# A change to a kernel

A Trainium2 kernel in Tile. Each change is traced through the code before it is run; then its result is given, and at the end why.

## The inputs

From the reference program:

~~~python
D_MODEL = 1024
BATCH = 1
SEQ = 512
DEPTH = 1
N_META = 16
ATT_HEADS = 4
ATT_HEAD_DIM = 64
ATT_V_DIM = 2 * ATT_HEAD_DIM
REC_HEADS = 4
REC_DK = 128
REC_DV = 128
ATT_WIDTH = ATT_HEADS * ATT_V_DIM
REC_WIDTH = REC_HEADS * REC_DV
MIX_WIDTH = ATT_WIDTH + REC_WIDTH
COL_SIZES = (
    ATT_HEADS * 2 * ATT_HEAD_DIM,
    ATT_HEADS * 2 * ATT_HEAD_DIM,
    ATT_WIDTH,
    REC_HEADS * REC_DK,
    REC_HEADS * REC_DK,
    REC_WIDTH,
    REC_WIDTH,
)
IN_COLS = sum(COL_SIZES)
SPLIT_POINTS = tuple(int(v) for v in np.cumsum(COL_SIZES)[:-1])
Q_BLOCK = 128
REC_CHUNK = 64
ROPE_THETA = 10000.0
PEER_HEADS = 8
PEER_QUERY_DIM = 256
N_KEYS = 128
N_EXPERTS = N_KEYS * N_KEYS
PEER_TOPK = 16
PEER_BLOCK = 128
EPS = 1e-6
DEPTH_2 = 4
N_MIXERS = 3
EXPAND = 2
D_INNER = EXPAND * D_MODEL
POOL_WINDOWS = (2, 4, 8, 16)
N_POOL_GROUPS = len(POOL_WINDOWS)
POOL_GROUP = D_INNER // N_POOL_GROUPS
CONV_WIDTH = 3
N_HEADS = 16
QK_NOPE_DIM = 128
QK_ROPE_DIM = 64
Q_LORA_RANK = 384
def setup_inputs(seed=0):
    out = dict(first_inputs(seed))
    for name, value in second_inputs(seed + 1).items():
        if name != "x":
            out[name + "_2"] = value
    return out
def setup_inputs(seed=0):
    import zlib
    import numpy as np
    out = dict(_drawn_inputs(seed))
    spreads = {}
    factors = {'diff_lambda_k2': 4.173,
     'pool_norm_2': 2.777,
     'pool_scale_2': 3.941,
     'conv_norm_2': 2.79,
     'mla_norm_2': 8.0,
     'mla_q_norm_2': 8.0,
     'mla_kv_norm_2': 8.0,
     'final_norm_2': 2.795}
    for name, (base, spread) in spreads.items():
        noise = np.random.default_rng([zlib.crc32(name.encode()), seed]).standard_normal(out[name].shape)
        drawn = base * np.exp(spread * noise) if base else spread * noise
        out[name] = __import__('jax').numpy.asarray(drawn.astype(out[name].dtype))
    for name, factor in factors.items():
        out[name] = (out[name] * factor).astype(out[name].dtype)
    return out
~~~

## The kernel

This version passes the check below. Parts that the changes do not touch are left out, as marked.

~~~python
import math
from contextlib import ExitStack
import numpy as np
import concourse.bass as bass
import concourse.tile as tile
from concourse import mybir
from concourse._compat import with_exitstack
F32 = mybir.dt.float32
F32R = mybir.dt.float32r
F16 = mybir.dt.float16
U32 = mybir.dt.uint32
U16 = mybir.dt.uint16
I32 = mybir.dt.int32
AF = mybir.ActivationFunctionType
OP = mybir.AluOpType
AX = mybir.AxisListType
PSUM = bass.MemoryType.PSUM
DRAM = bass.MemoryType.DRAM
NM = 16
S = 512
T = NM + S
D = 1024
KT = D // 128
H1 = 4
HD = 64
NH2 = 16
EPS = 1e-6
LAM_INIT = 0.8 - 0.6 * math.exp(-0.3 * 0)
ATT_SCALE2 = (128 + 64) ** -0.5
NEG = -1e30
GSCALE = 2.0 ** 14
MAGIC = 12582912.0
SHIFT = 18.0
# ... lines 34 to 43 stand in the diff
MBUFS = 18
FEW_RATE = (1.3, 1.6, 0.3)
GB = 32
ND = 384
WINDOWS = (2, 4, 8, 16)
_c = {}
_n = 0
for _name, _w in (("cos", T), ("sin", T), ("perm", 128), ("causal", 128), ("lev", 8 * 128),
                  ("invcnt", 64), ("invf", 1)):
    _c[_name] = (_n, _w)
    _n += _w
CST_COLS = _n
_v = {}
_n = 0
for _name, _w in (("mix", 8), ("ffn", 8), ("fin", 8), ("pool0", 8), ("pool1", 8), ("conv", 8),
                  ("mla", 8), ("fin2", 8), ("ps0", 16), ("ps1", 16), ("cw", 48), ("qn", 3),
                  ("kvn", 2), ("lb", 8), ("recn", 4), ("subln", 1), ("lam", 4)):
    _v[_name] = (_n, _w)
    _n += _w
VEC_COLS = _n
NCAND = 80
@with_exitstack
def tile_model(ctx: ExitStack, tc: tile.TileContext, xT, cst, vec, pos, w_in, w_tok, w_out, w_q, subk,
               u_t, v_t, u_rows, v_rows, pw_in, pw_grp, pw_out, cw_in, cw_out, mw_in, mw_q, mw_k, mw_v, mw_out, out,
               stop=None):
    nc = tc.nc
    vector, scalar, gpsimd, tensor, sync = nc.vector, nc.scalar, nc.gpsimd, nc.tensor, nc.sync
    cp = ctx.enter_context(tc.tile_pool(name="cp", bufs=1))
    hp = ctx.enter_context(tc.tile_pool(name="hp", bufs=1))
    wp = ctx.enter_context(tc.tile_pool(name="wp", bufs=4))
    xp = ctx.enter_context(tc.tile_pool(name="xp", bufs=KT))
    np_ = ctx.enter_context(tc.tile_pool(name="np", bufs=1))
    pm = ctx.enter_context(tc.tile_pool(name="pm", bufs=8, space=PSUM))
    cs = cp.tile([128, CST_COLS - 2 * T - 8 * 128], F32, name="cs")
    vc = cp.tile([128, VEC_COLS], F32, name="vc")
# ... lines 79 to 90 left out
    h = [H[:, kt, NM:] for kt in range(KT)]
    ident = cp.tile([128, 128], F32, name="ident")
    gpsimd.memset(ident, 1.0)
    gpsimd.affine_select(ident, ident, pattern=[[-1, 128]], base=0, channel_multiplier=1,
                         compare_op=OP.is_equal, fill=0.0)
# ... lines 96 to 101 left out
    def load_x():
        for kt in range(KT):
            sync.dma_start(H[:, kt], xT[kt])
# ... lines 105 to 107 left out
    def ptile():
        return pm.tile([128, 512], F32, name="mm")
    def load_w(src, n=1024, pool=None, bufs=None):
        pool = pool or wp
        raw = wp.tile([128, 1024], F32, name="wraw", bufs=3)
        sync.dma_start(raw[:, :n], src)
        hi = pool.tile([128, 1024], F32R, name="whi", bufs=bufs)
        scalar.copy(hi[:, :n], raw[:, :n])
# ... lines 116 to 118 left out
    def mm3(ps, sh, sl, mh, ml, start, stop):
        tensor.matmul(ps, sh, mh, start=start, stop=False)
        tensor.matmul(ps, sh, ml, start=False, stop=False)
        tensor.matmul(ps, sl, mh, start=False, stop=stop)
    def mm_steps(ps, w, off, x, stride=128):
        hi, lo = w
        us = 3 * x[0][0].shape[1] / 2400.0
        for k, (xh, xl) in enumerate(x):
# ... lines 127 to 129 left out
    def mm_tile(*args, **kw):
        for _ in mm_steps(*args, **kw):
            pass
    def rstd(ss, n, scale):
        p = ss.shape[0]
        t = np_.tile([128, 32], F32, name="rs_t", bufs=2)
        vector.tensor_scalar(t[:p, :n], ss, scale, EPS, op0=OP.mult, op1=OP.add)
# ... lines 137 to 139 left out
    def bcast_cols(ps, r, c, n=4, off=0):
        for t in range(n):
            tensor.matmul(ps[:, off + t * 128:off + (t + 1) * 128],
                          r[:, c + t:c + t + 1].to_broadcast([128, 128]), ident, start=True, stop=True)
    def sumsq(tiles, scales=None, two=False):
        acc = None
        n = tiles[0].shape[1]
        for i, t in enumerate(tiles):
            sq = np_.tile([128, T], F32, name="sq", bufs=2)
            scalar.activation(sq[:, :n], t, AF.Square, scale=scales[:, i:i + 1] if scales is not None else 1.0)
# ... lines 150 to 158 left out
    def norm_r(acc, width):
        ss = ptile()
        parts = acc if isinstance(acc, tuple) else (acc,)
        for t in range(4):
            for p in parts:
                tensor.matmul(ss[:, t:t + 1], p[:, t * 128:(t + 1) * 128], ones[:, 0:1], start=p is parts[0],
                              stop=p is parts[-1])
        return rstd(ss[:, 0:4], 4, 1.0 / width)
    def spread(r):
# ... lines 168 to 170 left out
        scalar.copy(rb[:, :512], pb)
        return rb[:, :512]
    def split(x32, n=512, tagp="x", pool=None, bufs=None):
# ... lines 174 to 176 left out
        scalar.copy(hi[:, :n], x32)
        vector.tensor_sub(lo[:, :n], x32, hi[:, :n].bitcast(F32))
        return hi[:, :n], lo[:, :n]
    def split_scaled(src, wc, n=512):
        hi = xp.tile([128, T], F32R, name="xh")
        lo = xp.tile([128, T], F32R, name="xl")
        scalar.activation(hi[:, :n], src, AF.Copy, scale=wc)
        vector.scalar_tensor_tensor(lo[:, :n], src, wc, hi[:, :n].bitcast(F32), op0=OP.mult, op1=OP.subtract)
        return hi[:, :n], lo[:, :n]
    def out_steps(wsrc, parts):
        for dp in range(4):
            w = load_w(wsrc[dp])
            for e in range(2):
                ps = ptile()
                yield from mm_steps(ps, w, e * 512, parts)
                vector.tensor_tensor(h[2 * dp + e], h[2 * dp + e], ps, op=OP.add)
    def accumulate_out(wsrc, parts):
        for _ in out_steps(wsrc, parts):
            pass
    def puller(feed):
        turn = [0]
        def pull(us):
            while us > 0 and feed:
                blocked = 0
                for _ in range(len(feed)):
                    turn[0] += 1
                    g = feed[turn[0] % len(feed)]
# ... lines 204 to 218 left out
    def token_mix():
        with tc.tile_pool(name="b1", bufs=1, reuse_waits="tile") as bp:
# ... lines 221 to 224 left out
            xs = [split_scaled(H[:, kt], vcol("mix", kt), T) for kt in range(KT)]
            pre[12] = load_w(w_in[12])
            acc = sumsq([H[:, kt] for kt in range(KT)])
# ... lines 228 to 236 left out
            def small_exp(x, n):
                e = bp.tile([128, 16], F32, name="se", bufs=2)
                scalar.activation(e[:, :n], x, AF.Sigmoid)
                scalar.activation(e[:, 8:8 + n], x, AF.Sigmoid, scale=-1.0)
# ... lines 241 to 268 left out
            def finish_norm():
# ... lines 270 to 282 left out
                tensor.matmul(pb[:, 0:NM], rt[:, 0:1].to_broadcast([128, 128]), ident[:, 0:NM], start=True, stop=True)
                scalar.copy(rb[:, 0:NM], pb[:, 0:NM])
                pb = ptile()
                bcast_cols(pb, rt, 1)
                scalar.copy(rb[:, NM:], pb)
            def mm_late(*args):
                for i, us in enumerate(mm_steps(*args)):
                    if i == 4:
                        while late:
                            late.pop(0)()
                    yield us
            def proj_real(c):
                w = pre.pop(c, None) or load_w(w_in[c])
# ... lines 296 to 298 left out
            def proj_all(c):
                w = pre.pop(c, None) or load_w(w_in[c])
                res = []
                for s in range(2):
                    ps = ptile()
                    sl = slice(264 * s, 264 * (s + 1))
                    yield from mm_late(ps[:, :264], w, 0, [(a[:, sl], b[:, sl]) for a, b in xs])
                    res.append((ps[:, :264], sl))
                return res
            def proj_tok(i, v):
                ws = [load_w(w_tok[i, k2]) for k2 in range(4)]
                for t in range(5):
                    ps = ptile()
                    m = NM if t == 0 else 128
                    sl = slice(0, NM) if t == 0 else slice(NM + (t - 1) * 128, NM + t * 128)
                    for kt in range(KT):
                        hi, lo = ws[kt // 2]
                        wsl = slice((kt % 2) * 512, (kt % 2) * 512 + 512)
                        mm3(ps[:m], xs[kt][0][:, sl], xs[kt][1][:, sl], hi[:, wsl], lo[:, wsl],
                            kt == 0, kt == KT - 1)
                        yield 0.64
                    scalar.activation(v[:m, t], ps[:m], AF.Copy, scale=rt[:m, t:t + 1])
                have.add(i)
            def rec_mm(hd):
                pf = yield from proj_all(16 + hd)
                pq = yield from proj_real(12 + hd)
                return pf, pq
            def rec_start(hd, pf, pq):
# ... lines 327 to 332 left out
                silu_to(q[:, :512], pq, rb[:, NM:])
                ready.append(rec_head(hd, kf, f, q))
# ... lines 335 to 341 left out
            def rec_head(hd, kf, f, q):
# ... lines 343 to 345 left out
                tiles = [slice(NM + j * 128, NM + (j + 1) * 128) for j in range(4)]
# ... lines 347 to 350 left out
                vector.tensor_tensor(AT[:, :, :128], pd.rearrange("p (j t) -> p j t", j=4),
                                     ident[:, None, :].to_broadcast([128, 4, 128]), op=OP.mult)
# ... lines 353 to 357 left out
                while b < 512:
                    pl = ptile()
                    if b < 128:
# ... lines 361 to 363 left out
                        vector.copy_predicated(
                            AT[:, :, :128].rearrange("p j (n two b) -> p j n two b", two=2, b=b)[:, :, :, 1],
                            pairs_of(lev[:, lv, :], b)[:, None, :, 1].to_broadcast([128, 4, 64 // b, b]),
                            pl[:, :256].rearrange("p (j n b) -> p j n b", j=4, b=b))
                    elif b == 128:
# ... lines 369 to 371 left out
                        for j in (0, 2):
                            scalar.copy(AT[:, j, 128:256], pl[:, j * 64:j * 64 + 128])
                    else:
# ... lines 375 to 377 left out
                        for j in (0, 1):
                            scalar.copy(AT[:, j, 256 - 128 * j:512 - 128 * j], pl[:, j * 256:(j + 1) * 256])
# ... lines 380 to 382 left out
                    q2 = pairs_of(qv, b)[:, :, 1]
# ... lines 384 to 388 left out
                    vector.tensor_tensor(kv, kv, tp[:, :, 1:2].to_broadcast([128, n2, b]), op=OP.mult)
                    vector.tensor_tensor(q2, q2, tp[:, m:, 0:1].to_broadcast([128, n2 - m, b]), op=OP.mult)
# ... lines 391 to 399 left out
                scalar.copy(ATm, pl[:NM])
                yield
                while 1 not in have:
                    yield
                po = ptile()
                vs = slice(hd * 128, (hd + 1) * 128)
# ... lines 406 to 409 left out
            def rope(ps, sl, dst, dsl, mul_r, then=None):
# ... lines 411 to 414 left out
                else:
                    scalar.copy(raw[:, :n], ps)
# ... lines 417 to 425 left out
                late.append(rest)
            def att_proj(hd):
# ... lines 428 to 431 left out
                rope(ps, slice(NM, T), qT, slice(0, S), False, lambda: ready.append(att_head(hd, kT, qT)))
            def att_scores(kT, qT, i):
# ... lines 434 to 436 left out
                for p in range(2):
                    rows = slice(p * 64, (p + 1) * 64)
# ... lines 439 to 443 left out
                    scalar.copy(s[:, :nk - 128], ps[:, :nk - 128])
# ... lines 445 to 453 left out
                    scalar.activation(s[:, :nk], s[:, :nk], AF.Sigmoid, bias=cf[:, p:p + 1],
                                      scale=rq8[:, i:i + 1], accum_out=cf[:, 4 + p:5 + p])
                    pr.append(s)
# ... lines 457 to 463 left out
            def att_head(hd, kT, qT):
# ... lines 465 to 467 left out
                for i in range(4):
# ... lines 469 to 472 left out
                    w = ws.pop(i)
                    pt = ptile()
                    for j in range(i + 1):
                        tensor.transpose(pt[:, j * 128:(j + 1) * 128], w[:, NM + j * 128:NM + (j + 1) * 128], ident)
                    pt2 = ptile()
                    tensor.transpose(pt2[:NM, :128], w[:, :NM], ident)
                    wT = at()
                    scalar.copy(wT[:, :nk - NM], pt[:, :nk - NM])
                    wm = bp.tile([NM, 128], F32, name="wm", bufs=2)
                    scalar.copy(wm, pt2[:NM, :128])
                    yield
                    while 0 not in have:
                        yield
                    po = po or ptile()
                    vs = slice(hd * 128, (hd + 1) * 128)
                    qs = slice(i * 128, (i + 1) * 128)
# ... lines 489 to 495 left out
            def head_norm(i, po, wc):
                o = at()
                scalar.copy(o[:, :512], po)
# ... lines 499 to 519 left out
            def base():
                def throttle():
                    while len(ready) > 1:
# ... lines 523 to 542 left out
                while None in heads[4:]:
                    yield None
                parts = []
                for hd in range(4):
                    o = heads[4 + hd]
                    vector.tensor_tensor(o[:, :512], o[:, :512], rgs[hd][:, :512], op=OP.mult)
                    parts.append(split(o[:, :512]))
                yield from out_steps(w_out[1], parts)
            feed = [base()]
            pull = puller(feed)
            while feed or live or ready:
                while ready and len(live) < 3:
                    live.append(ready.pop(0))
# ... lines 556 to 563 left out
    def peer():
        with tc.tile_pool(name="ped", bufs=1, space=DRAM, reuse_waits="tile") as dp:
            hid_d = dp.tile([EARLY // 2, 128, 2, ND], F32, name="hid_d")
            g_d = dp.tile([32, 128, ND // GB, 4, GB], F32, name="g_d")
            order = list(range(EARLY // 16, 8)) + list(range(EARLY // 16))
            srcs = [u_t[e] for e in range(EARLY)]
            for gr in order:
                srcs += [u_t[e] for e in range(gr * 16, gr * 16 + 16) if e >= EARLY]
                srcs += [v_t[gr * 8 + q2, half] for half in range(2) for q2 in range(8)]
            ws = []
            def ahead():
                while srcs and len(ws) <= AHEAD:
                    ws.append(load_w(srcs.pop(0)))
            def next_w():
                ahead()
                return ws.pop(0)
            with tc.tile_pool(name="pg", bufs=1, reuse_waits="tile") as gp:
                few = Few(gp)
                with tc.tile_pool(name="pe", bufs=1, reuse_waits="tile") as bp:
                    with tc.manual_schedule():
                        xn = peer_early(bp, hid_d, g_d, ahead, next_w, few)
                with tc.tile_pool(name="pv", bufs=1, reuse_waits="tile") as bp:
                    few.more = bp
                    with tc.manual_schedule():
                        peer_late(bp, hid_d, g_d, order, next_w, xn, few)
    class Few:
        def __init__(self, gp):
            self.gp = gp
            self.xg = gp.tile([128, 1024], F32, name="xg", bufs=1)
# ... lines 593 to 599 left out
        def upto(self, n):
            while self.steps is not None and self.done < n:
# ... lines 602 to 605 left out
        def run(self):
# ... lines 607 to 609 left out
            y = gp.tile([128, 1024], F32, name="xg", bufs=1)
            rows = []
            def fetch(n):
                table, j = (u_rows, n) if n < 128 else (v_rows, n - 128)
                if self.more is not None and turn[0] % ROWS_LATE >= ROWS:
                    t = self.more.tile([128, 1024], F32, name="row", bufs=ROWS_LATE - ROWS)
                else:
                    t = gp.tile([128, 1024], F32, name="row", bufs=ROWS)
                turn[0] += self.more is not None
                gpsimd.indirect_dma_start(out=t, out_offset=None, in_=table,
                                          in_offset=bass.IndirectOffsetOnAxis(ap=self.gi[:, j:j + 1], axis=0))
                rows.append(t)
            turn = [0]
            ahead = 0
            for n in range(256):
                while ahead < min(256, n + (ROWS if self.more is None else ROWS_LATE)):
                    fetch(ahead)
                    ahead += 1
                t = rows.pop(0)
                j = n % 128
                if n < 128:
                    vector.scalar_tensor_tensor(t, t, 1.0, self.xg, op0=OP.mult, op1=OP.mult, accum_out=hid[:, j:j + 1])
                    if j % 16 == 15:
                        js = slice(j - 15, j + 1)
                        scalar.activation(act[:, js], hid[:, js], AF.Gelu)
                        vector.tensor_tensor(act[:, js], act[:, js], self.gg[:, js], op=OP.mult)
                elif j == 0:
                    vector.tensor_scalar(y, t, act[:, j:j + 1], None, op0=OP.mult)
                else:
                    vector.scalar_tensor_tensor(y, t, act[:, j:j + 1], y, op0=OP.mult, op1=OP.add)
                yield n + 1
            for q in range(2):
                ps = ptile()
                for kt in range(4):
                    c = (q * 4 + kt) * 128
                    tensor.transpose(ps[:, kt * 128:(kt + 1) * 128], y[:, c:c + 128], ident)
# ... lines 646 to 652 stand in the diff
        acc = sumsq(h)
        iotax = bp.tile([128, 128, 2], F16, name="iotax")
        gpsimd.iota(iotax, pattern=[[1, 128], [0, 2]], base=0, channel_multiplier=0,
                    allow_small_or_imprecise_dtypes=True)
        iotaa = bp.tile([128, 16, 16], F16, name="iotaa")
        gpsimd.iota(iotaa, pattern=[[1, 16], [0, 16]], base=0, channel_multiplier=0,
                    allow_small_or_imprecise_dtypes=True)
        sv = [bp.tile([128, 8, 2, 16], F32, name="sv%d" % t) for t in range(4)]
        si = [bp.tile([128, 8, 2, 16], U32, name="si%d" % t) for t in range(4)]
        def list_scores(c, q):
            ps = ptile()
            for t in range(4):
                tensor.matmul(ps[:, t * 128:(t + 1) * 128], q[:, t * 128:(t + 1) * 128], sk[:, c, :],
                              start=True, stop=True)
            def take():
                for t in (3, 0, 1, 2):
                    p = ps[:, t * 128:(t + 1) * 128]
                    v8 = sv[t][:, c // 2, c % 2]
                    i8 = si[t][:, c // 2, c % 2]
                    rep = bp.tile([128, 128], F32, name="rep", bufs=2)
                    vector.max(v8[:, 0:8], p)
                    vector.max_index(i8[:, 0:8], v8[:, 0:8], p)
                    vector.match_replace(rep, v8[:, 0:8], p, -3.0e38)
                    vector.max(v8[:, 8:16], rep)
                    vector.max_index(i8[:, 8:16], v8[:, 8:16], rep)
                    yield 1.7
# ... lines 679 to 694 stand in the diff
                c = next(side[0], None)
                if c is None:
                    side.pop(0)
                else:
                    us -= c
        rb, r = [None], [None]
        ws = list(pre)
        last = None
        for c in range(16):
            if c + 2 < 16:
                ws.append(load_w(w_q[c + 2]))
            else:
                ahead()
            if c == 5:
                r[0] = norm_r(acc, D)
            if c == 6:
                rb[0] = spread(r[0])
            ps = ptile()
            mm_tile(ps, ws.pop(0), 0, xw)
            if last is not None:
                side.append(list_scores(c - 1, last))
            last = bp.tile([128, 512], F32, name="qT", bufs=2)
            scalar.copy(last, ps)
# ... lines 718 to 727 stand in the diff
            vector.tensor_copy(sf, si[tt])
            cand = bp.tile([128, 8, NCAND], F32, name="cand", bufs=1)
            vector.tensor_tensor(cand[:, :, 0:16], svt[:, :, 0, 0:1].to_broadcast([128, 8, 16]), svt[:, :, 1, :], op=OP.add)
            vector.tensor_tensor(cand[:, :, 16:72].rearrange("p h (a b) -> p h a b", b=8),
                                 svt[:, :, 0, 1:8].rearrange("p h (a o) -> p h a o", o=1).to_broadcast([128, 8, 7, 8]),
                                 svt[:, :, 1, None, 0:8].to_broadcast([128, 8, 7, 8]), op=OP.add)
            vector.tensor_tensor(cand[:, :, 72:80], svt[:, :, 0, 8:16], svt[:, :, 1, 0:1].to_broadcast([128, 8, 8]),
                                 op=OP.add)
            yield 1.6
            tv = bp.tile([128, 8, 16], F32, name="tv", bufs=1)
            tp = bp.tile([128, 8, 16], U32, name="tp", bufs=1)
            for hd in range(8):
                rep = bp.tile([128, 128], F32, name="rep", bufs=2)
                vector.max(tv[:, hd, 0:8], cand[:, hd])
                vector.max_index(tp[:, hd, 0:8], tv[:, hd, 0:8], cand[:, hd])
                vector.match_replace(rep[:, :NCAND], tv[:, hd, 0:8], cand[:, hd], -3.0e38)
                vector.max(tv[:, hd, 8:16], rep[:, :NCAND])
                vector.max_index(tp[:, hd, 8:16], tv[:, hd, 8:16], rep[:, :NCAND])
                yield 1.5
            room = np_.tile([128, T], F32, name="acc", bufs=2)
            rci = room[:, 0:256].bitcast(U32).rearrange("p (x k) -> p x k", x=2)
            rc = np_.tile([128, T], F32, name="acc", bufs=2)[:, 0:256].rearrange("p (x k) -> p x k", x=2)
            tpv = tp.rearrange("p h k -> p (h k)")
            vector.tensor_scalar(rci[:, 0], tpv, 3, None, op0=OP.logical_shift_right)
            vector.tensor_scalar(rci[:, 1], tpv, 7, None, op0=OP.bitwise_and)
            vector.tensor_copy(rc, rci)
            e9 = room[:, 256:384]
            ab = bp.tile([128, 2, 8, 16], F16, name="ab", bufs=1)
            abv = ab.rearrange("p x h k -> p x (h k)")
            vector.scalar_tensor_tensor(e9, rc[:, 0], 9.0, rc[:, 1], op0=OP.is_equal, op1=OP.mult)
            vector.tensor_sub(rc[:, 1], rc[:, 1], e9)
            yield 1.2
            b8 = room[:, 384:512]
            vector.tensor_scalar(b8, rc[:, 0], 1.0, 8.0, op0=OP.is_equal, op1=OP.mult)
            vector.tensor_add(abv[:, 1], rc[:, 1], b8)
            vector.tensor_scalar(rc[:, 0], rc[:, 0], -1.0, 0.0, op0=OP.add, op1=OP.max)
            vector.tensor_add(abv[:, 0], rc[:, 0], e9)
            yield 0.8
            ij = bp.tile([128, 3, 128], F32, name="ij", bufs=2)
            sh4 = [128, 4, 16, 16]
            for x in range(2):
                for hh in range(2):
                    hs = slice(4 * hh, 4 * hh + 4)
                    eq = np_.tile([128, T], F32, name="rb", bufs=2)[:, :512].bitcast(F16)
                    eq = eq.rearrange("p (h a k) -> p h a k", h=4, a=16)
                    vector.tensor_tensor(eq, ab[:, x, hs, None, :].to_broadcast(sh4),
                                         iotaa[:, None, :, :].to_broadcast(sh4), op=OP.is_equal)
                    vector.tensor_tensor(eq, eq, sf[:, hs, x, :].rearrange("p h (a o) -> p h a o", o=1).to_broadcast(sh4),
                                         op=OP.mult)
                    yield 1.9
                    for n in (8, 4, 2):
                        vector.tensor_tensor(eq[:, :, :n], eq[:, :, :n], eq[:, :, n:2 * n], op=OP.add)
                    vector.tensor_tensor(ij[:, x].rearrange("p (h k) -> p h k", h=8)[:, hs], eq[:, :, 0], eq[:, :, 1],
                                         op=OP.add)
                    yield 1.2
            if tt == 3:
                exf = room[:, 256:384]
                vector.scalar_tensor_tensor(exf, ij[:, 0], 128.0, ij[:, 1], op0=OP.mult, op1=OP.add)
                vector.tensor_copy(few.gi, exf)
            gt = ij[:, 2].rearrange("p (h k) -> p h k", h=8)
            sh = [128, 8, 16]
            vector.tensor_tensor(gt, tv, tv[:, :, 0:1].to_broadcast(sh), op=OP.subtract)
            scalar.activation(gt, gt, AF.Sigmoid, bias=mshift, scale=r[0][:, tt:tt + 1])
            yield 0.5
            z = bp.tile([128, 16], F32, name="z", bufs=2)
            vector.tensor_reduce(z[:, 0:8], gt, axis=AX.X, op=OP.add)
            vector.reciprocal(z[:, 8:16], z[:, 0:8])
            if tt == 3:
                gt = few.gg.rearrange("p (h k) -> p h k", h=8)
            vector.tensor_tensor(gt, ij[:, 2].rearrange("p (h k) -> p h k", h=8),
                                 z[:, 8:16].rearrange("p (h o) -> p h o", o=1).to_broadcast(sh), op=OP.mult)
            yield 0.6
# ... lines 800 to 858 stand in the diff
            mm_tile(ps[:, :ND], next_w(), 0, xn)
            if e % 2 == 0:
                hid[0] = bp.tile([128, 2, ND], F32, name="hid", bufs=2)
            scalar.activation(hid[0][:, e % 2], ps[:, :ND], AF.Gelu)
            if e % 2:
# ... lines 864 to 880 stand in the diff
        for n, gr in enumerate(order):
            kinds += [0] * 16 if gr * 16 >= EARLY else []
            kinds += [1] * 8 + [2 if n < 7 and order[n + 1] * 16 < EARLY else 1] * 8
        share = (256 - few.done) / sum(FEW_RATE[k] for k in kinds[:-4])
        rows = [float(few.done)]
        def slot(kind):
            assert kind == kinds.pop(0)
            rows[0] += FEW_RATE[kind] * share
            few.upto(int(rows[0]))
        def weighted(srcs, g, q):
            ms = []
            for src in srcs:
                m = np_.tile([128, T], F32, name="sq", bufs=2)
                vector.tensor_tensor(m[:, :ND].rearrange("p (a b) -> p a b", b=GB),
# ... lines 895 to 913 stand in the diff
                parts = []
                for q in range(16):
                    ps = ptile()
# ... lines 917 to 934 stand in the diff
                        for dt in range(4):
# ... lines 936 to 945 stand in the diff
            parts = coming
        few.upto(10 ** 6)
    def final_norm():
        rb = ptile()
        bcast_cols(rb, norm_r(sumsq(h, two=True), D), 0)
        for kt in range(KT):
            vector.scalar_tensor_tensor(h[kt], h[kt], vcol("fin2", kt), rb, op0=OP.mult, op1=OP.mult)
    def pool_layer(L):
        with tc.tile_pool(name="pl", bufs=1, reuse_waits="tile") as bp:
            pre = [load_w(pw_in[L, c]) for c in range(2)]
            if L == 0:
                w12 = bp.tile([128, KT], F32, name="w12")
                vector.tensor_tensor(w12, vcol("fin", 0, KT), vcol("pool0", 0, KT), op=OP.mult)
            else:
                w12 = vcol("pool1", 0, KT)
            xw = [split_scaled(h[kt], w12[:, kt:kt + 1]) for kt in range(KT)]
            rb = None
            if L == 0:
                acc0 = sumsq(h)
                acc1 = bp.tile([128, 512], F32, name="acc1")
                vector.tensor_copy(acc1, acc0[:, :512])
                acc = sumsq(h, vcol("fin", 0, KT))
            else:
                acc = sumsq(h)
            def first_norm():
                ss = ptile()
                for t in range(4):
                    ts_ = slice(t * 128, (t + 1) * 128)
                    tensor.matmul(ss[:, t:t + 1], acc1[:, ts_], ones[:, 0:1], start=True, stop=True)
                    tensor.matmul(ss[:, 4 + t:5 + t], acc[:, ts_], ones[:, 0:1], start=True, stop=True)
                sc = bp.tile([128, 16], F32, name="sc")
                r1 = rstd(ss[:, 0:4], 4, 1.0 / D)
                vector.tensor_tensor(sc[:, 0:4], r1[:, 0:4], r1[:, 0:4], op=OP.mult)
                vector.tensor_tensor(sc[:, 4:8], sc[:, 0:4], ss[:, 4:8], op=OP.mult)
                r2 = rstd(sc[:, 4:8], 4, 1.0 / D)
                vector.tensor_tensor(sc[:, 8:12], r1[:, 0:4], r2[:, 0:4], op=OP.mult)
                return sc[:, 8:12], r1
            def first_apply(r1):
                rb1 = spread(r1)
                for kt in range(KT):
                    vector.scalar_tensor_tensor(h[kt], h[kt], vcol("fin", kt), rb1, op0=OP.mult, op1=OP.mult)
            def u_mm(g, c):
                wt = pre.pop(0) if pre else load_w(pw_in[L, g * 4 + c])
# ... lines 989 to 991 left out
            def u_pool(g, ps):
# ... lines 993 to 997 left out
                while k < w:
# ... lines 999 to 1013 left out
            def z_part(g, first):
                res = []
                for c in range(4):
# ... lines 1017 to 1020 left out
                    res.append(z)
                return res
            def grp_part(g, pooled, z):
                res = []
                for c2 in range(2):
                    wt = load_w(pw_grp[L, g, c2])
                    for e in range(2):
# ... lines 1028 to 1031 left out
                        res.append(split(z[c], tagp="mx", pool=bp, bufs=6))
# ... lines 1033 to 1043 left out
            for g in range(4):
                z = z_part(g, pz)
                nxt = [u_pool(g + 1, u_mm(g + 1, c)) for c in range(4)] if g < 3 else None
# ... lines 1047 to 1050 left out
                pooled = nxt
    def conv_layer():
        with tc.tile_pool(name="cl", bufs=1, reuse_waits="tile") as bp:
            pre = {c: load_w(cw_in[c]) for c in (16, 32)}
            xw = [split_scaled(h[kt], vcol("conv", kt)) for kt in range(KT)]
            acc = sumsq(h)
            rb2 = bp.tile([128, 512], F32, name="rb2")
            def proj(c):
                if c in done:
                    return done.pop(c)
                wt = pre.pop(c, None) or load_w(cw_in[c])
# ... lines 1062 to 1073 left out
            for c in range(16):
                pc = proj(16 + c)
                t1 = bp.tile([128, 512], F32, name="t1", bufs=3)
                scalar.copy(t1, pc)
# ... lines 1078 to 1083 left out
                scalar.activation(y, ch[:, NM - 2:T - 2], AF.Copy, scale=vcol("cw", c))
# ... lines 1085 to 1094 left out
                mixed.append(split(y, tagp="mx", pool=bp, bufs=7))
# ... lines 1096 to 1098 left out
    def mla_layer():
        with tc.tile_pool(name="ml", bufs=1, reuse_waits="tile") as bp:
            def tt():
                return bp.tile([128, 512], F32, name="t", bufs=16)
            pre = [load_w(mw_in[c]) for c in range(2)]
            xw = [split_scaled(h[kt], vcol("mla", kt)) for kt in range(KT)]
            acc = sumsq(h)
            def rope(src, dst):
                pr = ptile()
                tensor.matmul(pr, ccol("perm"), src, start=True, stop=True)
                t1 = np_.tile([128, T], F32, name="sq", bufs=2)[:, :512]
                vector.tensor_tensor(t1, pr, sin, op=OP.mult)
                vector.tensor_tensor(src, src, cos, op=OP.mult)
                vector.tensor_tensor(dst, src, t1, op=OP.add)
            posi = bp.tile([128, 512], I32, name="t", bufs=16)
            sync.dma_start(posi, bass.AP(tensor=pos.tensor, offset=pos.offset, ap=[[0, 128], [1, 512]]))
            ang = tt()
            vector.tensor_copy(ang, posi)
            vector.tensor_scalar(ang, ang, ccol("invf"), None, op0=OP.mult)
            kk = tt()
# ... lines 1119 to 1136 left out
            scalar.activation(cos, ang, AF.Sin, scale=-1.0, bias=sgn[:, 1:2])
            lat, lats = [], []
            pss = []
            for c in range(6):
# ... lines 1141 to 1144 left out
                wt = pre.pop(0) if pre else load_w(mw_in[c])
                ps = ptile()
                mm_tile(ps, wt, 0, xw)
                pss.append(ps)
            for ps in pss:
                t = tt()
                vector.tensor_tensor(t, ps, rb, op=OP.mult)
                lat.append(t)
            zz = {}
            def gate(e):
# ... lines 1155 to 1157 left out
                z = tt()
# ... lines 1159 to 1164 left out
            accq2 = tt()
            vector.tensor_copy(accq2, accq[:, :512])
            acckv = sumsq(lat[3:5])
            for _ in gate(0):
                pass
            krt = tt()
            rope(lat[5], krt)
            krh, krl = split(krt, tagp="kr", pool=bp, bufs=1)
            for c in range(5):
# ... lines 1174 to 1176 left out
                scalar.activation(hi, lat[c], AF.Copy, scale=wc)
                vector.scalar_tensor_tensor(lo, lat[c], wc, hi.bitcast(F32), op0=OP.mult, op1=OP.subtract)
                lats.append((hi, lo))
            for _ in gate(1):
# ... lines 1181 to 1192 left out
            def query(e):
# ... lines 1194 to 1196 left out
                t = tt()
                scalar.copy(t, ps)
                qn[e] = t
            def query_rope(e2):
# ... lines 1201 to 1203 left out
                t0 = tt()
                scalar.copy(t0, ps)
                def rest():
                    t = tt()
                    rope(t0, t)
                    lo = bp.tile([128, 512], F32R, name="t", bufs=16)
                    stk = [bp.tile([128, 512], F32R, name="qr", bufs=4) for _ in range(2)]
                    for e, (mine, other) in enumerate(((slice(0, 64), slice(64, 128)), (slice(64, 128), slice(0, 64)))):
                        scalar.copy(stk[e][mine], t[mine])
# ... lines 1213 to 1216 left out
            def keys(e):
# ... lines 1218 to 1220 left out
                t = tt()
                vector.tensor_tensor(t, ps, rkvb[0], op=OP.mult)
                kn[e] = t
            def values(e2):
                hi, lo = load_w(mw_v[e2], 512)
                v = bp.tile([128, 4, 256], F32, name="vv", bufs=3)
                for t in range(4):
                    ps = ptile()
                    tsl = slice(t * 128, (t + 1) * 128)
                    for k in range(2):
                        ks = slice(k * 256, (k + 1) * 256)
                        mm3(ps[:, :256], kvl[k][0][:, tsl], kvl[k][1][:, tsl], hi[:, ks], lo[:, ks], k == 0, k == 1)
                    scalar.activation(v[:, t], ps[:, :256], AF.Copy, scale=rqs[:, 4 + t:5 + t])
                    yield 0.66
                vv[e2] = v
            def project(g):
                parts = [mixed.pop(4 * g + q) for q in range(4)]
                yield from out_steps(mw_out[g], parts)
            st = {}
            def unit_a(e, i):
                nk = (i + 1) * 128
                qs = slice(i * 128, (i + 1) * 128)
                rows = slice((e % 2) * 64, (e % 2) * 64 + 64)
# ... lines 1244 to 1247 left out
                s = tt()
# ... lines 1249 to 1252 left out
                scalar.activation(s[:, :nk], ps[:, :nk], AF.Sigmoid, bias=cf[:, 1:2], scale=rqs[:, i:i + 1],
# ... lines 1254 to 1257 left out
            def unit_b(e, i):
                s = st[e, i]
                nk = (i + 1) * 128
                pt = ptile()
                for j in range(i + 1):
                    tensor.transpose(pt[:, j * 128:(j + 1) * 128], s[:, j * 128:(j + 1) * 128], ident)
                sT = tt()
                scalar.copy(sT[:, :nk], pt[:, :nk])
                st[e, i] = sT
            po = {}
            def unit_c(e, i):
                sT = st.pop((e, i))
                if i == 0:
                    po[e] = ptile()
                qs = slice(i * 128, (i + 1) * 128)
# ... lines 1273 to 1276 left out
            def base():
# ... lines 1278 to 1282 left out
                yield from keys(0)
                yield from query(1)
                yield from keys(1)
                for e in range(16):
                    while at_head[0] < e:
                        yield None
                    if e + 2 < 16:
# ... lines 1290 to 1294 left out
                        yield from keys(e + 2)
# ... lines 1296 to 1299 left out
            def need(*tests):
                while not all(k in d for d, k in tests):
                    pull(0.5)
            units = [(e, i) for e in range(16) for i in range(4)]
            for u in range(-2, 64):
# ... lines 1305 to 1311 left out
                if u >= 0:
                    e, i = units[u]
                    unit_c(e, i)
                    if i == 3:
                        at_head[0] = e + 1
                        need((zz, e))
                        z = zz.pop(e)
                        vector.tensor_tensor(z, z, po.pop(e), op=OP.mult)
                        mixed[e] = split(z, tagp="mx", pool=bp, bufs=4)
                        if e % 4 == 3:
                            feed.append(project(e // 4))
                pull(FILL)
            while feed:
# ... lines 1325 to 1331 left out
        if stop is None or name in stop:
# ... lines 1333 to 1369 left out
def _pack(inp):
# ... lines 1371 to 1395 left out
    for i, n in enumerate(("q1", "k1", "q2", "k2")):
# ... lines 1397 to 1411 left out
    def pairs(w):
        t = _tiles(w, 4)
        return t.reshape(-1, 2, 128, 512).transpose(0, 2, 1, 3).reshape(-1, 128, 1024)
    def quarters(w):
        return np.stack([pairs(w[i * 512:(i + 1) * 512]) for i in range(4)])
    w = g["w_out"][0]
    a["w_out"] = np.stack([pairs(w[:512]), pairs(w[512:])])
    a["pw_grp"] = np.stack([np.stack([pairs(g["pool_w_grp_2"][l, i]) for i in range(4)]) for l in range(2)])
# ... lines 1420 to 1434 left out
def kernel(**inputs):
# ... lines 1436 to 1441 left out
    for name in _ARGS:
        arrays[f"in_{name}_dram"] = packed[name]
        args.append(nc.dram_tensor(f"in_{name}_dram", packed[name].shape, mybir.dt.from_np(packed[name].dtype),
                                   kind="ExternalInput").ap())
    args.append(nc.dram_tensor("out_0_dram", (KT, 128, S), F32, kind="ExternalOutput").ap())
# ... lines 1447 to 1451 left out
~~~

## The check

Each version is built for the chip and then run in the instruction-level simulator with its race detector on. The run must end, and the outputs must be finite and agree with the reference within bounds. A version can fail by a data race, a semaphore race, a deadlock, NaN or inf, wrong values, a read of memory that it has not written, or a refusal by the build. The simulator fills memory that was never written with NaN and refuses most reads of bytes that still belong to an earlier tile. Tile gives a tile its slot at its first write; tiles of one tag take their slots in the order in which the code first writes them, while other ready work may be reordered; a deadlock over slots is found when the kernel is built.

## Change 1, to the kernel above

~~~diff
--- before.py
+++ after.py
@@ -34,10 +34,10 @@
 FILL = 1.8
 FILL1 = 1.1
 START = 2.0
-SIDE = 2.6
+SIDE = 2.75
 AHEAD = 2
 EARLY = 96
-FEW_EARLY = 64
+FEW_EARLY = 48
 ROWS = 3
 ROWS_LATE = 5
 HB = 8
@@ -646,7 +646,9 @@
                 hs = H[:, q * 4:(q + 1) * 4, NM + ND:]
                 vector.tensor_tensor(hs, hs, ps.rearrange("p (k t) -> p k t", k=4), op=OP.add)
     def peer_early(bp, hid_d, g_d, ahead, next_w, few):
-        sk = bp.tile([128, 128, GB], F32, name="stg", bufs=2).rearrange("p (h c) n -> p h (c n)", h=32)[:, :16]
+        room = bp.tile([128, 128, GB], F32, name="stg", bufs=2).rearrange("p (h c) n -> p h (c n)", h=32)
+        sk = room[:, :16]
+        xt = room[:, 16:24]
         sync.dma_start(sk, subk)
         pre = [load_w(w_q[c]) for c in range(2)]
         xw = [split_scaled(h[kt], vcol("ffn", kt)) for kt in range(KT)]
@@ -679,16 +681,17 @@
             return take()
         xn = []
         def experts_x():
-            pt = None
             for kt in range(KT):
                 t = np_.tile([128, T], F32, name="sq", bufs=2)
                 vector.scalar_tensor_tensor(t[:, :512], h[kt], vcol("ffn", kt), rb[0], op0=OP.mult, op1=OP.mult)
                 xn.append(split(t[:, :ND], ND))
-                if kt % 4 == 0:
-                    pt = ptile()
-                tensor.transpose(pt[:, kt % 4 * 128:(kt % 4 + 1) * 128], t[:, ND:512], ident)
-                if kt % 4 == 3:
-                    scalar.copy(few.xg[:, (kt - 3) * 128:(kt + 1) * 128], pt)
+                scalar.copy(xt[:, kt], t[:, ND:512])
+        def turn_x():
+            for q in range(2):
+                pt = ptile()
+                for kt in range(4):
+                    tensor.transpose(pt[:, kt * 128:(kt + 1) * 128], xt[:, q * 4 + kt], ident)
+                scalar.copy(few.xg[:, q * 512:(q + 1) * 512], pt)
         side = []
         def some(us):
             while us > 0 and side:
@@ -718,10 +721,8 @@
             some(4.0)
         experts_x()
         side.append(list_scores(15, last))
-        iT = bp.tile([128, ND], F16, name="iT")
-        jT = bp.tile([128, ND], F16, name="jT")
-        gT = bp.tile([128, ND], F16, name="gT")
-        gL = bp.tile([128, ND], F16, name="gL")
+        keys = bp.tile([128, ND // HB, 2, HB], F16, name="keys")
+        gts = bp.tile([128, ND // HB, 2, HB], F16, name="gts")
         def topk(tt):
             svt = sv[tt]
             sf = bp.tile([128, 8, 2, 16], F16, name="sf", bufs=1)
@@ -800,59 +801,59 @@
             if tt == 3:
                 few.start()
                 return
-            ts_ = slice(tt * 128, tt * 128 + 128)
+            bs = slice(tt * 128 // HB, (tt + 1) * 128 // HB)
             def turn():
                 pt = ptile()
                 for a in range(3):
                     tensor.transpose(pt[:, a * 128:(a + 1) * 128], ij[:, a], ident)
-                scalar.copy(iT[:, ts_], pt[:, 0:128])
-                scalar.copy(jT[:, ts_], pt[:, 128:256])
-                scalar.activation(gT[:, ts_], pt[:, 256:384], AF.Copy, scale=GSCALE)
-                scalar.activation(gf[tt], pt[:, 256:384], AF.Copy, scale=GSCALE)
-            gf[tt] = bp.tile([128, 128], F32, name="gf", bufs=2)
-            pend.append(turn)
+                for a in range(2):
+                    scalar.copy(keys[:, bs, a], pt[:, a * 128:(a + 1) * 128].rearrange("p (n b) -> p n b", b=HB))
+                pg = pt[:, 256:384].rearrange("p (n b) -> p n b", b=HB)
+                scalar.activation(gts[:, bs, 0], pg, AF.Copy, scale=GSCALE)
+                scalar.activation(gf[tt], pg, AF.Copy, scale=GSCALE)
+            gf[tt] = bp.tile([128, 128 // HB, HB], F32, name="gf", bufs=2)
+            later.append(turn)
         gf = {}
         def all_gates(tt):
-            ts_ = slice(tt * 128, tt * 128 + 128)
-            vector.tensor_sub(gL[:, ts_], gf.pop(tt), gT[:, ts_])
+            bs = slice(tt * 128 // HB, (tt + 1) * 128 // HB)
+            vector.tensor_sub(gts[:, bs, 1], gf.pop(tt), gts[:, bs, 0])
             yield 0.3
             for nb in range(tt * 128 // GB, (tt + 1) * 128 // GB):
                 yield from gates(nb)
         def gates(nb):
             stg = bp.tile([128, 128, GB], F32, name="stg", bufs=2)
             for h8 in range(GB // HB):
-                ns = slice(nb * GB + h8 * HB, nb * GB + (h8 + 1) * HB)
-                sh = [128, HB // 2, 128, 2]
+                blk = nb * GB // HB + h8
+                sh = [128, 2, HB // 2, 128, 2]
                 def pairs(t):
-                    return t[:, ns].rearrange("p (a o b) -> p a o b", o=1, b=2).to_broadcast(sh)
-                places = iotax[:, None, :, :].to_broadcast(sh)
-                oj = bp.tile(sh, F16, name="oj", bufs=2)
-                oe = bp.tile(sh, F16, name="oe", bufs=1)
-                oi = [bp.tile(sh, F16, name="oi%d" % q, bufs=2) for q in range(2)]
-                vector.tensor_tensor(oj, places, pairs(jT), op=OP.is_equal)
-                vector.tensor_tensor(oe, places, pairs(iT), op=OP.is_equal)
-                yield 1.4
-                for q, g in enumerate((gT, gL)):
-                    vector.tensor_tensor(oi[q], oe, pairs(g), op=OP.mult)
-                def dense(oj=oj, oi=oi, h8=h8, q4=0):
+                    return t[:, blk].rearrange("p q (a o b) -> p q a o b", o=1, b=2).to_broadcast(sh)
+                oh = bp.tile(sh, F16, name="oh", bufs=2)
+                og = bp.tile(sh, F16, name="og", bufs=2)
+                vector.tensor_tensor(oh, iotax[:, None, None, :, :].to_broadcast(sh), pairs(keys), op=OP.is_equal)
+                yield 1.25
+                vector.tensor_tensor(og, oh[:, 0:1].to_broadcast(sh), pairs(gts), op=OP.mult)
+                def dense(oh=oh, og=og, h8=h8, q4=0):
                     ps = ptile()
                     for q in range(4):
                         pq = ps[:, q * 128:(q + 1) * 128]
                         n = q4 * 4 + q
-                        tensor.matmul(pq, oj[:, n // 2, :, n % 2], oi[0][:, n // 2, :, n % 2], start=True, stop=False)
-                        tensor.matmul(pq, oj[:, n // 2, :, n % 2], oi[1][:, n // 2, :, n % 2], start=False, stop=True)
+                        for g in range(2):
+                            tensor.matmul(pq, oh[:, 1, n // 2, :, n % 2], og[:, g, n // 2, :, n % 2], start=g == 0,
+                                          stop=g == 1)
                     o = h8 * HB + q4 * 4
                     scalar.activation(stg[:, :, o:o + 4].rearrange("p i n -> p n i"),
                                       ps.rearrange("p (n i) -> p n i", n=4), AF.Copy, scale=1.0 / GSCALE)
                     if o + 4 == GB:
                         src = stg.rearrange("p (b i) n -> p b (i n)", b=32)
-                        for half in range(2):
-                            bs = slice(half * 16, half * 16 + 16)
-                            scalar.dma_start(g_d[bs, :, nb].rearrange("b p i n -> p b (i n)"), src[:, bs])
+                        for z in range(4):
+                            outs.append((g_d[z * 8:z * 8 + 8, :, nb].rearrange("b p i n -> p b (i n)"),
+                                         src[:, z * 8:z * 8 + 8]))
                 for q4 in range(HB // 4):
                     pend.append(lambda q4=q4, f=dense: f(q4=q4))
-                yield 1.4
+                yield 1.25
         pend = []
+        later = []
+        outs = []
         hid = [None]
         def u_tile(e):
             ps = ptile()
@@ -864,17 +865,23 @@
                 scalar.dma_start(hid_d[e // 2], hid[0])
         side += [topk(3), topk(0), topk(1), all_gates(0), topk(2), all_gates(1), all_gates(2)]
         for e in range(EARLY):
-            now, pend[:] = pend[:], []
+            now, pend[:], later[:] = pend[:], later[:], []
             u_tile(e)
+            if e == 1:
+                turn_x()
+            if outs:
+                scalar.dma_start(*outs.pop(0))
             for f in now:
                 f()
             few.upto(min(few.done + 1, int((e + 1) * FEW_EARLY / EARLY)))
             some(SIDE)
-        while side or pend:
-            now, pend[:] = pend[:], []
+        while side or pend or later:
+            now, pend[:], later[:] = pend[:], later[:], []
             for f in now:
                 f()
             some(2.4)
+        for o in outs:
+            scalar.dma_start(*o)
         return xn
     def peer_late(bp, hid_d, g_d, order, next_w, xn, few):
         kinds = []
@@ -895,19 +902,26 @@
                                      src.rearrange("p (a b) -> p a b", b=GB), g[:, :, q + len(ms), :], op=OP.mult)
                 ms.append(m)
             return [split(m[:, :ND], ND, tagp="m", pool=bp, bufs=MBUFS) for m in ms]
-        queue = []
-        def get_gates(gr):
-            t = bp.tile([128, ND // GB, 4, GB], F32, name="g", bufs=2)
-            sync.dma_start(t, g_d[gr])
-            queue.append(t)
+        gq, hq = [], []
         gates_of = [4 * gr + i for gr in order for i in range(4)]
-        def gates(q):
-            if q % 4 == 0:
-                if q or not queue:
-                    queue and queue.pop(0)
-                while len(queue) < 2 and gates_of:
-                    get_gates(gates_of.pop(0))
-            return queue[0]
+        hid_of = [gr * 8 + i for gr in order if gr * 16 < EARLY for i in range(8)]
+        def get_gates(eng):
+            if gates_of:
+                gq.append(bp.tile([128, ND // GB, 4, GB], F32, name="g", bufs=2))
+                eng.dma_start(gq[-1], g_d[gates_of.pop(0)])
+        def get_hid(eng):
+            if hid_of:
+                hq.append(bp.tile([128, 2, ND], F32, name="hh", bufs=2))
+                eng.dma_start(hq[-1], hid_d[hid_of.pop(0)])
+        for _ in range(2):
+            get_gates(sync)
+            get_hid(sync)
+        def gated(srcs, q):
+            r = weighted(srcs, gq[0], q % 4)
+            if (q + len(srcs)) % 4 == 0:
+                gq.pop(0)
+                get_gates(scalar)
+            return r
         parts = []
         for n, gr in enumerate(order):
             if gr * 16 >= EARLY:
@@ -917,18 +931,14 @@
                     mm_tile(ps[:, :ND], next_w(), 0, xn)
                     a = np_.tile([128, T], F32, name="acc", bufs=2)
                     scalar.activation(a[:, :ND], ps[:, :ND], AF.Gelu)
-                    parts += weighted([a[:, :ND]], gates(q), q % 4)
+                    parts += gated([a[:, :ND]], q)
                     slot(0)
-                queue.pop(0)
             coming = []
             nxt = order[n + 1] if n < 7 else None
             for half in range(2):
                 acc = [ptile() for _ in range(4)]
                 fetch = half and nxt is not None and nxt * 16 < EARLY
                 for q2 in range(8):
-                    if fetch:
-                        hh = bp.tile([128, 2, ND], F32, name="hh", bufs=2)
-                        sync.dma_start(hh, hid_d[nxt * 8 + q2])
                     w = next_w()
                     for q in range(2):
                         mh, ml = parts[q2 * 2 + q]
@@ -936,10 +946,10 @@
                             sl = slice(q * 512 + dt * 128, q * 512 + (dt + 1) * 128)
                             mm3(acc[dt][:, :ND], w[0][:, sl], w[1][:, sl], mh, ml, q2 + q == 0, q2 * 2 + q == 15)
                     if fetch:
-                        coming += weighted([hh[:, q] for q in range(2)], gates(q2 * 2), q2 * 2 % 4)
+                        hh = hq.pop(0)
+                        coming += gated([hh[:, q] for q in range(2)], q2 * 2)
+                        get_hid(scalar)
                     slot(2 if fetch else 1)
-                if fetch:
-                    queue.pop(0)
                 for dt in range(4):
                     hd = h[half * 4 + dt][:, :ND]
                     vector.tensor_tensor(hd, hd, acc[dt][:, :ND], op=OP.add)
~~~

### Trace

1. Hunks in order.
- Constants: `SIDE` 2.6 to 2.75, `FEW_EARLY` 64 to 48.
- `peer_early` head: one `stg` tile `room` carries `sk` (`[:, :16]`) and `xt` (`[:, 16:24]`).
- `experts_x`: copies into `xt`; the transposes move to `turn_x`, which writes `few.xg`.
- `iT/jT/gT/gL` become `keys` and `gts`, F16 [128, 48, 2, 8].
- `topk`: `turn` goes to `later`; `gf` is reshaped.
- `gates`: tags `oh` and `og`; the `g_d` stores are split in four and queued in `outs`.
- Early loop: calls `turn_x`, pops `outs` once per trip, shifts `later` into `pend`, drains `outs` at the end.
- `peer_late`: queues `gq` and `hq`, `gated`, prefetch on the scalar queue.

2. `room` and `xt`. The tile holds 128*32 floats, seen as [128, 32, 128]. `sk` takes rows 0..15 and `xt` rows 16..23, so they are disjoint. `scalar.copy(xt[:, kt], t[:, ND:512])` writes 128 columns for each kt 0..7, before `turn_x` reads them at e = 1. `t` is `sq` with two buffers, and each reader is issued before the reuse two trips later. This closes.

3. Does `few.xg` get written before `few` reads it? `few.start()` stands at the end of `topk(3)`. That generator first yields 1.6, eight times 1.5, 1.2, 0.8, four times (1.9 + 1.2), 0.5 and 0.6, which is 29.1 in all, and the leftover `list_scores` come before it. `turn_x` runs at e = 1, many trips earlier. The `y` tile of tag `xg` is first written at j == 0, n = 128, after the last `self.xg` read at n = 127. No fault here.

4. Shapes in `gates`. `t[:, blk]` is [128, 2, 8]; `pairs` makes it [128, 2, 4, 128, 2]. The Trainium skill, in its DVE operand page, gives a layout of three 3-D patterns for tensor-tensor. The four free dims must fold. For `keys`, q (step 8) and a (step 2, count 4) fold to [2, 8], leaving [0,128] and [1,2], three dims. `iotax` folds to [0,2],[0,4],[1,256], three dims. `oh[:, 0:1]` broadcast is [0,2],[1,1024]. The outputs are contiguous. All are expressible; whether the builder folds them is unseen, so a small risk remains. The matmul slices have a strided column pattern of step 2, as before. `oh[:, 1]` holds j and `oh[:, 0]` holds i, matching `keys[:, bs, a]` from `ij[:, a]`. The values agree with the old code.

5. Space: `oh` and `og` are 2*4*128*2*2 = 4096 bytes each, two buffers each, 16384. The old tags were 4096 + 2048 + 8192 = 14336. `keys` plus `gts` is 3072, as before. Growth is 2048 bytes; the total cannot be formed.

6. Does `later` deliver in time? `turn` enters `later` during `some` of trip e, moves to `pend` at e+1 and runs at e+2. `all_gates(0)` follows `topk(1)`, about ten trips after `topk(0)`. `all_gates(1)` separates `topk(2)` from `all_gates(2)`. `all_gates(1)` itself comes after `topk(2)`, long after `topk(1)`. `gf` has two buffers: `gf[2]` is first written after `gf.pop(0)` was read in `all_gates(0)`. In order.

7. The `stg` tiles against `outs`. The last `dense` of a block (h8 = 3, q4 = 1, o + 4 = 32 = GB) appends four stores to `outs`, each reading that block's `stg`. The printed emitters are `if outs: scalar.dma_start(*outs.pop(0))`, one per early trip, and the final `for o in outs`. `stg` has two buffers. The question: are all four stores of block nb issued before block nb+2 is first written?

8. Pace of `some(SIDE)`: 2.75 - 1.25 = 1.5, then 0.25, still > 0, then -1.0. So a trip inside `gates` takes three yields, not the 2.2 that the times suggest. A block has four h8 of two yields, 8 calls. The denses are appended in calls 2, 4, 6, 8 and run in the next trip, after that trip's pop.

9. Count within `all_gates(0)` with gate calls numbered from 1.
- Block 0's last dense is appended at call 8, block 1's at 16.
- Block 2's first dense is appended at call 18, block 3's at 26.
- Stores of block 0 enter `outs` one trip after call 8's trip t, so pops can start at t+2.
- Block 3's first dense runs in the trip after call 26. Calls 8 to 26 are 18 calls, six trips, so it runs at t+7. Pops at t+2..t+7 are six.
- Blocks 0 and 1 queued eight stores. Two stores of block 1 are still in `outs` when block 3's `scalar.activation(stg[...])` is issued.
- Block 2 at call 18 may already be short: 10 calls are three or four trips, and four pops are needed.

10. Where does this fall in the loop? About 19 leftover `list_scores` yields go at two per trip, near ten trips; three `topk` take roughly ten trips each. `all_gates(0)` starts near e = 40 to 45, well inside 96. No initial offset changes the six-trip count, since 18 calls at three per trip is exact. `all_gates(1)` and `all_gates(2)` run 64 calls back to back, about 21 trips for 32 stores, which is worse still.

11. Consequence. At block 3's first write both slots are held: block 2 is not yet fully written or stored, and block 1 has two reads not yet issued. The section is under `tc.manual_schedule()`, whose name and use point to the written order. Block 3's write needs block 1's release; that release needs DMAs placed later on the same scalar queue. That is a cycle over slots, found at build. Were the scheduler free to lift the ready DMAs ahead, it would resolve; the body of `manual_schedule` is not printed.

12. `peer_late`. `order` is 6, 7, 0..5. `gated` pops `gq` four times per group, 32 in all, equal to `gates_of`. `hid_of` has 48 entries, consumed 8 per fetch over 6 groups. Each `get_gates(scalar)` and `get_hid(scalar)` comes after the vector reads of the popped tile, so two buffers suffice. The index `q + len(ms)` stays below 4. The early `hid_d` reads follow the `scalar.dma_start(hid_d[e // 2], hid[0])` writes as tracked DRAM tiles. Nothing is found here.

13. Weighing. The numeric path, `xt`, `keys` and the late queues hold. The delayed stores do not keep up with a two-slot `stg`: six pops against eight needed, on every phase of the counter. Under the written order this should stop the build as a slot deadlock. The lesser risk is an operand refusal on the five-dim patterns. The forecast is a deadlock.

Verdict before the run: it deadlocks (chance of passing: 12 in 100).

### Result

The version deadlocked.

~~~text
DeadlockException: Deadlock detected!
Tile wraw_6517 (needed by I-6518, InstDMACopy from kernel.py::113) is waiting for a slot of tag 'wraw' (without tag= or offset=, a tile's tag is its name) of pool 'wp' (bufs=3); all of that tag's slots are held by wraw_6290, wraw_6372, wraw_6436.
Tile row_6570 (needed by I-6573, InstDMACopy from kernel.py::619) is waiting for a slot of tag 'row' (without tag= or offset=, a tile's tag is its name) of pool 'pg' (bufs=3); all of that tag's slots are held by row_6133, row_6279, row_6425.
Tile stg_6217 (needed by I-6268, InstActivation from kernel.py::844) is waiting for a slot of tag 'stg' (without tag= or offset=, a tile's tag is its name) of pool 'pe' (bufs=2); all of that tag's slots are held by stg_5800, stg_5994.
If the tiles on a line above must be live at the same time, raise bufs= for their tag or give some of them another tag.
  line 1457, in kernel: with _tile.TileContext(nc) as tc:
~~~

## Trying a fix

Steps 9 to 11 found it: `stg_6217` is the later gate block, I-6268 its first `scalar.activation`, and `stg_5800` and `stg_5994` hold both slots. The `wraw` and `row` lines are likely queues stalled behind it. The older block's stores must precede that write.

~~~diff
--- before.py
+++ after.py
@@ -834,4 +834,6 @@
                 vector.tensor_tensor(og, oh[:, 0:1].to_broadcast(sh), pairs(gts), op=OP.mult)
                 def dense(oh=oh, og=og, h8=h8, q4=0):
+                    while len(outs) > 4:
+                        scalar.dma_start(*outs.pop(0))
                     ps = ptile()
                     for q in range(4):
~~~

When a block's first `dense` runs, `outs` ends with the previous block's four stores; anything older belongs to the block whose slot is wanted, and the loop issues it first. The order stays first in, first out, no space is added, and the paced pop remains. `oh` and `og` stay within two slots at three calls per trip. A second fault hidden in the late queues or in space is the remaining risk, so passing is likely. Chance of passing: 80 in 100.

The patched version passed the check.

The run confirms the cause; the patched version was not run on a chip. The patch cures the fault for the check: it issues an older block's remaining stores just ahead of the write that reuses its slot. It gives up the spacing of one store per trip only where `outs` has fallen behind. Where the paced pops have already taken some or all of the previous block's four stores, as after `topk(2)`, nothing older is left and the loop does nothing. Two pops per trip, in the drain loop as well, would be another place to mend.

## Why change 1 failed

The rule comes from the message and the printed order: under `tc.manual_schedule()`, the instruction that frees a slot must not stand behind the slot's next first write on the same engine's queue, nor wait for one that does. Here the unissued store stands behind I-6268 on the scalar queue. Written order across engines is not the bar, since the message shows the sync and gpsimd queues already at I-6518 and I-6573. The kernel before the change met it by issuing both `scalar.dma_start` calls inside `dense`, straight after the block's last `scalar.activation`, so no store could wait behind a later block.

On a chip. The build stops while the instructions are being ordered, so no program exists and nothing reaches a chip.

The trace in hindsight. Steps 7 to 9 decided it, with step 11 closing the cycle. Step 9's six pops against eight stores for block 3 recount correctly, but block 3 is not the first to fail. Carried through from the first `some(SIDE)`, the printed yields put calls 8 and 18 three trips apart. That gives three pops against the four that block 2 needs, so block 2 is already one store short.

Step 10's start near e = 40 to 45 is too late: 19 `list_scores` yields take nearly ten trips and each `topk` takes about nine, so `all_gates(0)` starts at e = 36. Step 11 is also wrong that block 2 is not yet fully written at block 3's first write: `pend` runs in order, so every `dense` of block 2 comes before the first of block 3, and only stores are outstanding. Step 11 leaned on the name of `manual_schedule`, whose body is not printed; the result fits that reading.

The patched version keeps the folded operands of step 4 and the extra 2048 bytes of step 5, so the build accepts both; it also keeps the late queues of step 12.

To carry over. When a change moves the last readers of a rotating tile into a queue drained once per trip under a manual schedule, count the pops between a block's last write and the first write that reuses its slot, taking the calls per trip from the actual budget loop rather than from the quotient of the times.
